# A change to a kernel

A Trainium2 kernel in raw Bass. Each change is traced through the code before it is run; then its result is given, and at the end why.

## The inputs

From the reference program:

~~~python
D_MODEL = 1024
BATCH = 1
SEQ = 1024
DEPTH = 2
DEC_BATCH = 8
DEC_SEQ = 4
PAST_LEN = 8192
PAGE_SIZE = 128
N_MIXERS = 2
BRANCH = D_MODEL
HEAD_DIM = 128
N_HEADS = BRANCH // HEAD_DIM
HEAD_DK = HEAD_DIM
HEAD_DV = HEAD_DIM
CONV_W = 3
HGRN_CHUNK = 64
N_CONV_LAYERS = (DEPTH + 1) // 2
N_HGRN_LAYERS = DEPTH // 2
RMS_EPS = 1e-6
LOG_F_FLOOR = -20.0
kernel_name = "hybrid_shortconv_hgrn2_decode_step"
_drawn_inputs = setup_inputs
def setup_inputs(seed: int = 0) -> dict:
    key = jax.random.key(seed)
    ks = jax.random.split(key, 11)
    E = BRANCH
    return {
        "x_prompt": jax.random.normal(ks[0], (BATCH, SEQ, D_MODEL), jnp.float32),
        "x_sample": jax.random.normal(ks[1], (DEC_BATCH, DEC_SEQ, D_MODEL), jnp.float32),
        "state_conv": jax.random.normal(ks[2], (N_CONV_LAYERS, DEC_BATCH, CONV_W - 1, E), jnp.float32),
        "state_hgrn": 0.5 * jax.random.normal(ks[3], (N_HGRN_LAYERS, DEC_BATCH, N_HEADS, HEAD_DK, HEAD_DV), jnp.float32),
        "norm_pre": 1.0 + 0.05 * jax.random.normal(ks[4], (DEPTH, D_MODEL), jnp.float32),
        "w_in": jax.random.normal(ks[5], (DEPTH, D_MODEL, 4 * E), jnp.float32) * D_MODEL ** -0.5,
        "conv_w": jax.random.normal(ks[6], (N_CONV_LAYERS, CONV_W, E), jnp.float32) * CONV_W ** -0.5,
        "hgrn_lb_logits": 0.5 * jax.random.normal(ks[7], (N_HGRN_LAYERS, E), jnp.float32),
        "hgrn_onorm": 1.0 + 0.05 * jax.random.normal(ks[8], (N_HGRN_LAYERS, HEAD_DV), jnp.float32),
        "w_out": jax.random.normal(ks[9], (DEPTH, E, D_MODEL), jnp.float32) * E ** -0.5,
        "norm_post": 1.0 + 0.05 * jax.random.normal(ks[10], (DEPTH, D_MODEL), jnp.float32),
    }
def setup_inputs(seed=0):
    import zlib
    import numpy as np
    out = dict(_drawn_inputs(seed))
    spreads = {}
    factors = {}
    for name, (base, spread) in spreads.items():
        noise = np.random.default_rng([zlib.crc32(name.encode()), seed]).standard_normal(out[name].shape)
        drawn = base * np.exp(spread * noise) if base else spread * noise
        out[name] = __import__('jax').numpy.asarray(drawn.astype(out[name].dtype))
    for name, factor in factors.items():
        out[name] = (out[name] * factor).astype(out[name].dtype)
    return out
~~~

## The kernel

This version passes the check below. Parts that the changes do not touch are left out, as marked.

~~~python
from contextlib import ExitStack
import concourse.bass as bass
from concourse import mybir
F32 = mybir.dt.float32
F32R = mybir.dt.float32r
U8 = mybir.dt.uint8
ALU = mybir.AluOpType
ACT = mybir.ActivationFunctionType
AX = mybir.AxisListType
P = 128
HP = P // 2
D = 1024
KT = D // P
NP = 1024
NB, NS = 8, 4
NSAMP = NB * NS
T = NP + NSAMP
CH = T // 3
NCH = 3
# ... lines 20 to 29 left out
HALF = D // 2
# ... lines 31 to 35 left out
PARTS = 4
class Events:
    def __init__(self, sem, names):
        self.sem, self.names = sem, list(names)
# ... lines 40 to 49 left out
    def at(self, round_, name):
        return round_ * len(self.names) + self.index[name] + 1
def build(nc, x_prompt, x_sample, state_conv, state_hgrn, norm_pre, w_in, conv_w, lb_logits, onorm,
          w_out, norm_post, y_prompt, y_sample, conv_p, conv_s, hgrn_p, hgrn_s):
    ctx = ExitStack()
    with ctx:
        def sb(name, shape, dt=F32):
            return ctx.enter_context(nc.sbuf_tensor(name, shape, dt))
        def sem(name):
            return ctx.enter_context(nc.semaphore(name))
        REG = 2 * KT * T
        SLOT = 2 * KH * HT
        reg_a = sb("reg_a", [P, REG], F32R)
        reg_b_at = nc.sbuf_base
        reg_b = sb("reg_b", [P, REG], F32R)
        ARENA = 11800
        arena_at = nc.sbuf_base
        arena = sb("arena", [P, ARENA])
        assert arena_at == reg_b_at + 4 * REG
        wsplit = sb("wsplit", [P, 2, 2, KT, P], F32R)
        wraw = sb("wraw", [P, 2, KT, P])
# ... lines 71 to 80 left out
        def wout_tile(reg, m):
            if m < 2:
                return [wsplit[:, m, i].rearrange("p k c -> p (k c)") for i in range(2)]
            at = 2 * (m - 2) * D
            return [reg[:, at + i * D:at + (i + 1) * D] for i in range(2)]
# ... lines 86 to 142 left out
        r_Q, r_f, r_q, r_kr, r_vr, r_g = [pl.take(T) for _ in range(6)]
# ... lines 144 to 148 left out
        r_tt = sb("r_tt", [P, T // 2])
# ... lines 150 to 158 left out
        r_o = r_kr
# ... lines 160 to 162 left out
        def rows_at(at):
            return arena[:, at:at + D]
        o_x = [rows_at(i * D) for i in range(3)]
        o_n = [rows_at((3 + i) * D) for i in range(2)]
        o_t = rows_at(5 * D + 224 + T)
        o_g = rows_at(8 * T + 64)
        o_tr = [rows_at(8 * T + 64 + (1 + i) * D) for i in range(2)]
        assert 8 * T + 64 + 3 * D <= ARENA
        y_smp = [rows_at(5 * D), o_tr[0]]
        STAGE_AT = (5 * D + 224 + T + D, 8 * T + 64 + 2 * D)
# ... lines 173 to 179 stand in the diff
        x_in = [sem(f"x_in{i}") for i in range(3)]
# ... lines 181 to 186 stand in the diff
                         + [f"b{g}{s}" for g in range(3) for s in "abc"]
                         + ["d0", "d1", "d2", "e0", "e1", "e2", "qb0", "as0"])
        S_AN = Events(sem("start_act_norm"), ["sq", "sd"])
        S_AT = Events(sem("start_act_split"), ["hi"])
        S_DN = Events(sem("start_dve_norm"), ["rs", "xn"])
        S_DT = Events(sem("start_dve_split"), ["ta", "tb"])
        S_LO = Events(sem("start_dve_lo"), ["lo"])
# ... lines 194 to 199 left out
        F_DVE = Events(sem("first_dve"), ["st", "cw", "a0", "a1", "a2", "last", "o"])
# ... lines 201 to 206 left out
        C_DVE = Events(sem("conv_dve"), [n.format("a") for n in PAIR] + ["u0", "u10", "u11", "st", "cw", "a0", "a1", "a2", "last"]
# ... lines 208 to 211 left out
        y_done, w_used, part_done, part_moved = sem("y_done"), sem("w_out_used"), sem("part_done"), sem("part_moved")
# ... lines 213 to 215 left out
        V_TR = Events(sem("turn_dve"), ["ga", "gb", "lo"])
        A_TR = Events(sem("turn_act"), ["hi"])
# ... lines 218 to 221 left out
        S_STG = Events(sem("sample_stage_act"), ["hi", "lo"])
# ... lines 223 to 225 left out
        PR = Events(sem("rec_pe"), ["vt", "dg", "kst", "L8", "L16", "us", "os", "L32", "L64",
                                    "kt", "u", "o0", "o1"])
        VR = Events(sem("rec_dve"), ["lb", "v3", "qc", "k", "fa", "f", "tt", "g4", "g3", "ri", "i3", "i2", "i1", "kq",
# ... lines 229 to 231 left out
        AR = Events(sem("rec_act"), ["gc", "vh", "vt", "kts", "os", "sqs", "kt", "sq0", "sq1", "sd"])
        pool_rec, pool_one, am_zero = sem("rec_pool"), sem("gate_ones"), sem("am_zero")
        E_ACT = Events(sem("last_head_act"), ["fa", "k", "qc"])
        ot_done, o_rdy, o_hi, o_lo = sem("ot_done"), sem("o_rdy"), sem("o_hi"), sem("o_lo")
# ... lines 236 to 241 left out
        NW2, NW3 = NW1 + KT, NW1 + 5 * KT
        LOADED = 2 * (KT - 1)
        G_IN2 = 4 * NQ
        G_OUT2 = G_IN2 + 4 * KT * NCH
# ... lines 246 to 250 left out
            return w[:, bass.ds(col, P)].rearrange("(k p) c -> p k c", p=P)
        def emptied(n):
            return n + 1
# ... lines 254 to 260 stand in the diff
        block = ctx.enter_context(nc.Block())
        @block.sync
        def _(sp):
            def load_w(n, src, slot, half, guard=True):
                if guard:
                    sp.wait_ge(w_lo, n - 1)
                sp.dma_start(wraw[:, slot], src).then_inc(w_in_s[slot], 16)
            def load_input(i):
                r = rows_of(i)
                src = x_prompt[0, i * P:(i + 1) * P, :] if i < 8 else x_sample.rearrange("b s d -> (b s) d")
                sp.dma_start(st_x[i % 3][0:r, :], src).then_inc(x_in[i % 3], 16)
            load_input(0)
            for src, row, n in ((norm_pre, PRE, 2), (norm_post, POST, 2), (conv_w[0], CW, 3), (lb_logits, LBL, 1)):
                sp.dma_start(st_vec[row:row + n * KT, :], src.rearrange("l (k p) -> (l k) p", p=P)).then_inc(vec_in, 16)
            sp.dma_start(st_vec[ONRM:ONRM + 1, :], onorm).then_inc(vec_in, 16)
            sp.dma_start(st_row[0:2 * NB, :], state_conv[0].rearrange("b w c -> (b w) c")).then_inc(cst_in, 16)
            for i in range(9):
                if i >= 3:
                    sp.wait_ge(S_DN.sem, S_DN.at(i - 3, "xn"))
                if i:
                    load_input(i)
                if i == 3:
                    load_w(0, wsrc(w_in[0], 0), 0, 0, False)
# ... lines 284 to 288 left out
            def load_pair(n, side, first=False):
                p = 2 * n + side
                for slot, t in ((0, 1 + 2 * side), (1, 2 * side)):
                    src = wsrc(w_in[0], n * P + (P + COL0[t]))
                    if first:
                        sp.wait_ge(w_lo, 3 + slot)
                    else:
                        sp.wait_ge(W_LO.sem, W_LO.at(p - 1, ("m4", "m3")[slot]))
                    sp.dma_start(wraw[:, slot], src).then_inc(w_in_s[slot], 16)
# ... lines 298 to 302 left out
            def wrows(w, k):
                return w[k * P:(k + 1) * P, :].rearrange("p (k c) -> p k c", k=KT)
# ... lines 305 to 307 left out
            def load_x(i):
                if i >= 3:
                    sp.wait_ge(V_PO.sem, V_PO.at(i - 3, "xn"))
                    sp.wait_ge(stored[i % 3], 16 * (i // 3))
                sp.dma_start(o_x[i % 3][0:rows_of(i), :], x_rows(i, False)).then_inc(xr_in[i % 3], 16)
            for k in range(KT):
                if k < 2:
                    sp.wait_ge(W_LO.sem, W_LO.at(LASTP, ("m4", "m3")[k]))
                load_w(NW1 + k, wrows(w_out[0], k), k % 2, None, k >= 2)
            sp.wait_ge(tail_act, 2)
            sp.dma_start(conv_p[0, 0], c_last18[0:2, :]).then_inc(cout, 16)
            sp.dma_start(conv_s[0].rearrange("b w c -> (b w) c"), c_last18[2:18, :]).then_inc(cout, 16)
            sp.wait_ge(oc_lo, KT)
            sp.wait_ge(cout, 32)
            sp.dma_start(o_g, norm_post[0:1, :].broadcast_to([P, D])).then_inc(g_in, 16)
            QC, FC, VC, ZC = 0, D, 2 * D, 3 * D
            for i in range(TT):
                if i == 0:
                    for first in range(3):
                        load_x(first)
                    load_w(NW2, wsrc(w_in[1], VC), 0, None)
                    load_w(NW2 + 1, wsrc(w_in[1], QC), 1, None)
                sp.wait_ge(V_PO.sem, V_PO.at(i, "x1"))
                sp.dma_start(x1_dram[i * P:i * P + rows_of(i), :], o_x[i % 3][0:rows_of(i), :]).then_inc(stored[i % 3], 16)
                if i + 3 < TT:
                    load_x(i + 3)
            load_w(NW2 + 2, wsrc(w_in[1], FC), 0, None)
            with sp.Fori(1, KT) as j:
# ... lines 336 to 343 stand in the diff
            sp.wait_ge(sp_out, KT * 16)
            sp.wait_ge(o_lo, KT)
            def load_x1(n):
                i = ORDER2[n]
                if n >= 3:
                    sp.wait_ge(stored[n % 3], 48 + 16 * (n // 3))
                sp.dma_start(o_x[n % 3][0:rows_of(i), :], x1_dram[i * P:i * P + rows_of(i), :]).then_inc(xr_in[n % 3], 16)
            load_x1(0)
            sp.dma_start(o_g, norm_post[1:2, :].broadcast_to([P, D])).then_inc(g_in, 16)
            load_x1(1)
            load_x1(2)
            for n in range(TT):
                i = ORDER2[n]
                if n == TT - 1:
                    sp.wait_ge(first_half_x, 1)
                    sp.dma_start(x_rows(i, True)[:, 0:HALF], o_x[n % 3][0:rows_of(i), 0:HALF]).then_inc(stored[n % 3], 16)
                    sp.wait_ge(V_P2.sem, V_P2.at(n, "x"))
                    sp.dma_start(x_rows(i, True)[:, HALF:], o_x[n % 3][0:rows_of(i), HALF:]).then_inc(stored[n % 3], 16)
                    continue
                sp.wait_ge(V_P2.sem, V_P2.at(n, "x"))
                sp.dma_start(x_rows(i, True), o_x[n % 3][0:rows_of(i), :]).then_inc(stored[n % 3], 16)
                if n + 3 < TT:
                    load_x1(n + 3)
            sp.wait_ge(cout, 32)
            for i in range(3):
                sp.wait_ge(stored[i], 96 + 16 * (i == (TT - 1) % 3))
        @block.gpsimd
        def _(pool):
# ... lines 372 to 407 left out
            def spread_v(h):
                pool.wait_ge(VR.sem, VR.at(h, "tt"))
                if h:
                    pool.wait_ge(ot_done, h)
                ones = arena[:, 0:2 * T].rearrange("p (g b n) -> p g b n", g=2, n=B8)[:, :, :, B4 - 1]
                pool.memset(ones, 1.0).then_inc(pool_one, 1)
                pool.wait_ge(VR.sem, VR.at(h, "kq"))
                pool.memset(r_am, 0.0).then_inc(am_zero, 1)
                pool.wait_ge(VR.sem, VR.at(h, "vs"))
                pool.tensor_tensor(kv_stk[0:STK, 0:NB * P].rearrange("p (b v) -> p b v", b=NB),
# ... lines 418 to 439 stand in the diff
            pe.wait_ge(vec_in, 5 * 16)
            nc.tensor.transpose(bank[7][:, 0:65], st_vec[0:65, :], ident[0:65, 0:65]).then_inc(K_PE, 1)
            pe.wait_ge(cst_in, 16)
            for k in range(KT):
                mm = nc.tensor.transpose(bank[6][:, k * 16:(k + 1) * 16], st_row[0:16, k * P:(k + 1) * P],
                                         ident[0:16, 0:16])
                if k < NQ:
                    mm.then_inc(bank_free[k], 1)
# ... lines 448 to 461 left out
            def group(b, w, src, c, use, mid=None):
                pe.wait_ge(bank_free[b], emptied(use))
# ... lines 464 to 470 left out
                mm.then_inc(proj_done, 1)
            def slot(i):
                return [wsplit[:, i, 0], wsplit[:, i, 1]]
            def first_group(g):
                t, q = (g % 2, g // 2) if g < 2 * NQ else (g // NQ, g % NQ)
                b = J0_BANK[g % 4]
                pe.wait_ge(bank_free[g % 4], emptied(g // 4))
                pe.wait_ge(w_lo, t + 1)
                pe.wait_ge(S_LO.sem, S_LO.at(q, "lo"))
# ... lines 480 to 486 left out
                mm.then_inc(proj_done, 1)
# ... lines 488 to 557 left out
            pe.wait_ge(C_DVE.sem, C_DVE.at(KT - 2, "last"))
# ... lines 559 to 566 left out
            def sample_products(k, halves_, w, src, layer, start, stop):
                own = slice(NP, T)
                pe.wait_ge(S_STG.sem, S_STG.at(layer, "lo"))
                for b, half in halves_:
# ... lines 571 to 574 left out
                    def low():
                        return nc.tensor.matmul(bank[b][0:NSAMP, :], src[0][:, k, own], w[1][:, cols],
                                                start=False, stop=stop, skip_group_check=True)
# ... lines 578 to 584 left out
            def products(k, halves_, w, src, i, start, stop):
                r = rows_of(i)
                if i == TT - 1:
                    return sample_products(k, halves_, w, src, 0 if src is o0 else 1, start, stop)
                for side, terms in ((0, (0, 1)), (1, (0,))):
                    for b, half in halves_:
                        for wi in terms:
                            mm = nc.tensor.matmul(bank[b][0:r, :], src[side][:, k, i * P:i * P + r],
                                                  w[wi][:, half * HALF:(half + 1) * HALF],
                                                  start=(start and side == 0 and wi == 0), stop=(stop and side == 1))
                return mm
# ... lines 596 to 639 left out
            h1, o1 = planes(reg_a), planes(reg_b)
            def tokens(c, n=P):
                return slice(c * P, c * P + n)
            def level(h, m):
# ... lines 644 to 649 left out
                else:
                    for i in range(2 * CK):
                        at, rows = i * HP, slice(i % 2 * HP, (i % 2 + 1) * HP)
# ... lines 653 to 661 left out
            def rec(h, s, last):
# ... lines 663 to 673 left out
                    nc.tensor.transpose(bank[7][0:STK, 128:256], r_vt[:, CK * P:CK * P + STK], ident[:, :]).then_inc(PR.now("vt"), 1)
                elif s == 3:
                    pe.wait_ge(VR.sem, VR.at(h, "vs"))
                    for i in range(2 * CK):
                        at, rows = i * HP, slice(i % 2 * HP, (i % 2 + 1) * HP)
# ... lines 679 to 686 left out
                elif s == 6:
# ... lines 688 to 692 left out
                    pe.wait_ge(AR.sem, AR.at(h, "vt"))
# ... lines 694 to 696 left out
                    mm.then_inc(PR.now("us"), 1)
# ... lines 698 to 706 left out
                    mm.then_inc(PR.now("os"), 1)
# ... lines 708 to 713 left out
                elif s == 8:
# ... lines 715 to 717 left out
                    mm.then_inc(PR.now("kt"), 1)
                elif s == 9:
                    pe.wait_ge(AR.sem, AR.at(h, "kt"))
# ... lines 721 to 723 left out
                    mm.then_inc(PR.now("u"), 1)
                elif s == 10:
                    pe.wait_ge(VR.sem, VR.at(h, f"s{CK - 1}"))
                    for c in range(CK):
# ... lines 728 to 731 left out
                        if c % 4 == 3:
                            mm.then_inc(PR.now(f"o{c // 4}"), 1)
            def tile(n, s, use):
                pe.wait_ge(w_lo, n + 1)
                for c in range(NCH):
                    yield lambda c=c, mid=None: group(c, slot(s), h1, c, use, mid)
            for n, (i, c) in enumerate(FIRST):
                pe.wait_ge(w_lo, NW2 + i + 1)
                if i == 0:
                    pe.wait_ge(V_TR.sem, V_TR.at((2, 5, 8)[c], "lo"))
# ... lines 742 to 745 left out
            def iteration(j, last):
                base = NW2 - 1 + 4 * j
                for t in range(4):
                    runs = list(tile(base + t, (1 + t) % 2, bank_use(base + t)))
                    for c in range(NCH):
                        runs[c](mid=(lambda: rec(j - 1, MID, last)) if 3 * t + c == 7 else None)
                        rec(j - 1, 3 * t + c, last)
# ... lines 753 to 790 stand in the diff
            for n, i in enumerate(ORDER2):
                b = 2 * (n % 4)
                where = ((b, 0), (b + 1, 1))
# ... lines 794 to 797 left out
                if n == TT - 1:
                    for half in range(2):
                        for k in range(KT):
                            mm = products(k, where[half:half + 1], wout_tile(reg_a, k), o1, i, k == 0, k == KT - 1)
                        mm.then_inc(y_done, 1)
                    continue
                if i >= PARTS:
                    for k in range(KT - 1):
                        products(k, where, wout_tile(reg_a, k), o1, i, k == 0, False)
                if n == 0:
                    pe.wait_ge(o_lo, KT)
                    pe.wait_ge(w_lo, NW3 + KT)
                products(KT - 1, where, wout_tile(reg_a, KT - 1), o1, i, i < PARTS, True).then_inc(y_done, 1)
        @block.scalar
        def _(act):
            A = nc.scalar.activation
            def split_hi(s, half, used, dst=None):
                act.wait_ge(w_in_s[s], (half + LOADED) * 16)
                act.wait_ge(proj_done, used)
                A(wsplit[:, s, 0] if dst is None else dst, wraw[:, s], ACT.Copy).then_inc(w_hi, 1)
            def normalise(i):
# ... lines 819 to 825 left out
                A(small[0:r, 16 + i:17 + i], small[0:r, i:i + 1], ACT.Sqrt, bias=eps[0:r, :],
                  scale=1.0 / D).then_inc(S_AN.now("sd"), 1)
            def first_hi(t):
                act.wait_ge(w_in_s[t % 2], 16 * (t // 2 + 1))
                if t >= 2:
                    act.wait_ge(proj_done, 2 * NQ - 1 + t % 2)
                A(wsplit[:, t % 2, 0], wraw[:, t % 2], ACT.Copy).then_inc(w_hi, 1)
            def token_hi(q):
# ... lines 834 to 837 left out
                ins.then_inc(S_AT.now("hi"), 1)
            us = c_u[:, UL:].rearrange("p (b s) -> p b s", b=NB)
            def first_v(q):
                act.wait_ge(proj_done, 2 * q + 1)
# ... lines 842 to 846 left out
                ins.then_inc(bank_free[b], 1)
# ... lines 848 to 1025 left out
                        act.wait_ge(VR.sem, VR.at(h, "qc"))
# ... lines 1027 to 1064 left out
            def rec(h, s, last):
# ... lines 1066 to 1075 left out
                elif s == 1:
                    if last is None:
                        act.wait_ge(V_TR.sem, V_TR.at(TT - 1, "lo"))
# ... lines 1079 to 1081 left out
                    act.wait_ge(PR.sem, PR.at(h, "vt"))
                    A(v_stk[0:STK, :], bank[7][0:STK, P:2 * P], ACT.Copy).then_inc(AR.now("vh"), 1)
                    for half in range(2):
                        ins = A(r_vt[:, half * 512:(half + 1) * 512], bank[5 + half][:, :], ACT.Copy)
                    ins.then_inc(AR.now("vt"), 1)
                    if last is not None:
                        turn_hi(last)
                elif s == 5:
                    act.wait_ge(PR.sem, PR.at(h, "kst"))
                    act.wait_ge(pool_rec, h + 1)
                    A(kv_stk[0:STK, CK * P:], bank[7][0:STK, 0:P], ACT.Copy).then_inc(AR.now("kts"), 1)
                elif s == 6:
                    act.wait_ge(PR.sem, PR.at(h, "os"))
                    A(r_os[:, :], bank[7][:, 0:P], ACT.Copy).then_inc(AR.now("os"), 1)
                    act.wait_ge(AR.sem, AR.at(h, "os"))
                    A(bank[7][:, P:2 * P], r_os[:, :], ACT.Square,
                      accum_out=small[:, CK:CK + 1]).then_inc(AR.now("sqs"), 1)
# ... lines 1099 to 1101 left out
                elif s == 8:
                    act.wait_ge(PR.sem, PR.at(h, "kt"))
                    for half in range(2):
                        ins = A(r_kt[:, half * 512:(half + 1) * 512], bank[5 + half][:, :], ACT.Copy)
                    ins.then_inc(AR.now("kt"), 1)
                elif s == 10:
                    act.wait_ge(PR.sem, PR.at(h, "o1"))
                    for half in range(2):
                        A(r_sq[:, half * 512:(half + 1) * 512], bank[3 + half][:, :], ACT.Square).then_inc(AR.now(f"sq{half}"), 1)
                    act.wait_ge(VR.sem, VR.at(h, "r1"))
                    A(small[:, 16:17 + CK], small[:, 0:CK + 1], ACT.Sqrt, bias=eps[:, :], scale=1.0 / P).then_inc(AR.now("sd"), 1)
# ... lines 1113 to 1115 left out
            for n, (i, c) in enumerate(FIRST):
                if n == 6:
                    for k in range(3):
                        act.wait_ge(stored[k], 48)
                    act.wait_ge(V_TR.sem, V_TR.at(TT - 1, "lo"))
                if n:
                    evac("vqf"[i], c, G_IN2 + n + 1, None)
                if n == 4:
                    split_hi(0, (NW2 + 2) // 2 + 1, G_IN2 + 5)
                if n == 5:
                    split_hi(1, (NW2 + 3) // 2 + 1, G_IN2 + 6)
            def iteration(j, last):
                for t, kind in enumerate("qzvf"):
                    for c in range(NCH):
                        if c == 0:
                            split_hi(t % 2, 2 * j + (NW2 + t) // 2 + 1, G_IN2 - 3 + 3 * t + 12 * j)
                        evac(kind, c, G_IN2 - 3 + 3 * t + c + 1 + 12 * j, j - 1)
                        rec(j - 1, 3 * t + c, last)
            iteration(1, None)
            with act.Fori(2, KT) as j:
                iteration(j, j - 2)
# ... lines 1137 to 1166 stand in the diff
                i = ORDER2[n]
                r = rows_of(i)
                if n >= 2:
                    act.wait_ge(V_P2.sem, V_P2.at(n - 2, "ms"))
# ... lines 1171 to 1174 left out
                for half in range(2):
                    act.wait_ge(y_done, TT + n + 1 + (half if n == TT - 1 else 0))
                    if i < PARTS:
                        act.wait_ge(V_Y.sem, V_Y.at(i, f"y{half}"))
                    if i == TT - 1:
                        act.wait_ge(S_SUM.sem, S_SUM.at(1, f"y{half}"))
                        src = y_smp[1][:, half * HALF:(half + 1) * HALF]
                    else:
                        src = o_part(i, half) if i < PARTS else bank[2 * (n % 4) + half]
                    square(src[0:r, :], o_n[n % 2][:, half * HALF:(half + 1) * HALF], A_P2,
# ... lines 1185 to 1193 left out
        def _(dve):
            V = nc.vector
            def split_lo(count, s, dst=None, hi=None):
                dve.wait_ge(w_hi, count)
                d, h = (wsplit[:, s, 1], wsplit[:, s, 0]) if dst is None else (dst, hi)
                V.tensor_tensor(d, wraw[:, s], h.bitcast(F32), ALU.subtract).then_inc(w_lo, 1)
# ... lines 1200 to 1205 left out
            V.tensor_tensor(st_lb[:, 0], cst[:, LBL:LBL + KT], cst[:, LBL:LBL + KT], ALU.subtract).then_inc(K_DVE, 1)
# ... lines 1207 to 1215 left out
            def token_lo(q):
                dve.wait_ge(S_AT.sem, S_AT.at(q, "hi"))
# ... lines 1218 to 1310 left out
            def block_lo(p, *names):
                for name in names:
                    dve.wait_ge(W_HI.sem, W_HI.at(p, name))
                    hi, lo = w_block(name)
# ... lines 1315 to 1362 left out
            def conv_o_lo(k):
                dve.wait_ge(oc_hi, k + 1)
                hi, lo = planes(reg_a)
                V.tensor_tensor(lo[:, k], o_raw[:, k * T:(k + 1) * T], hi[:, k].bitcast(F32), ALU.subtract).then_inc(oc_lo, 1)
            def out_lo(k):
                hi, lo = [w.rearrange("p (k c) -> p k c", k=KT) for w in wout_tile(reg_b, k)]
                split_lo(NW1 + k + 1, k % 2, lo, hi)
# ... lines 1370 to 1455 left out
            def scaled_y(n, r, V_ev, A_ev, sources, x_ready, split=False):
                for half in range(2):
# ... lines 1458 to 1460 left out
                    part = slice(half * HALF, (half + 1) * HALF)
# ... lines 1462 to 1470 left out
                part = slice(HALF if split else 0, D)
# ... lines 1472 to 1477 left out
                    dve.wait_ge(A_TR.sem, A_TR.at(i - 2, "hi"))
                    dve.wait_ge(V_TR.sem, V_TR.at(i - 2, "lo"))
# ... lines 1480 to 1488 left out
                dve.wait_ge(A_TR.sem, A_TR.at(i, "hi"))
# ... lines 1490 to 1521 left out
            def level(h, m):
                dve.wait_ge(VR.sem, VR.at(h, f"u{m // 2}"))
                dve.wait_ge(PR.sem, PR.at(h, f"L{m}"))
# ... lines 1525 to 1537 left out
                elif m >= 32:
                    for i in range(64 // m):
                        rows, cols = slice(2 * i * m, (2 * i + 1) * m), slice((2 * i + 1) * m, (2 * i + 2) * m)
# ... lines 1541 to 1553 left out
            def prepare(h, final=False):
                V.tensor_copy(lbh[:, :].unsqueeze(2), lb[:, :, bass.ds(h, 1)]).then_inc(VR.now("lb"), 1)
                for c in range(NCH):
                    dve.wait_ge(bank_free[c], emptied(bank_use(NW2) + 3 + 4 * h))
                V.tensor_copy(r_vt[:, CK * P:CK * P + STK].rearrange("p (g t) -> p g t", g=3),
                              r_vr[:, NP:].unsqueeze(1).broadcast_to([P, 3, NSAMP])).then_inc(VR.now("v3"), 1)
                if final:
                    dve.wait_ge(E_ACT.sem, E_ACT.at(0, "fa"))
                else:
                    V.tensor_copy(r_Q, r_q).then_inc(VR.now("qc"), 1)
                    dve.wait_ge(VR.sem, VR.at(h, "lb"))
                    V.tensor_scalar(r_K, r_kr, lbh[:, 1:2], None, ALU.mult).then_inc(VR.now("k"), 1)
                    V.tensor_scalar(r_f, r_f, lbh[:, 1:2], lbh[:, 0:1], ALU.mult, ALU.add).then_inc(VR.now("fa"), 1)
                    dve.wait_ge(VR.sem, VR.at(h, "fa"))
                V.tensor_scalar(r_f, r_f, F_FLOOR, None, ALU.max).then_inc(*VR.many(*(("qc", "k", "fa", "f") if final else ("f",))))
                dve.wait_ge(VR.sem, VR.at(h, "f"))
                V.tensor_tensor(r_tt[:, :], every(r_f, 2, 0), every(r_f, 2, 1), ALU.mult).then_inc(VR.now("tt"), 1)
            def gate(h):
                dve.wait_ge(ot_done, h + 1)
                for a, b, src in ((0, 512, bank[5][:, :]), (512, NP, bank[6][:, :])):
                    V.scalar_tensor_tensor(r_o[:, a:b], src, cst[:, ONRM:ONRM + 1], r_g[:, a:b], ALU.mult, ALU.mult)
                grouped = bank[7][:, 256:256 + P].rearrange("p (g n) -> p g n", g=NG)[:, :, 0:GR]
                V.scalar_tensor_tensor(r_o[:, NP:].rearrange("p (g n) -> p g n", g=NG), grouped, cst[:, ONRM:ONRM + 1],
                                       r_g[:, NP:].rearrange("p (g n) -> p g n", g=NG), ALU.mult, ALU.mult).then_inc(o_rdy, 1)
            def turn_lo(h):
# ... lines 1579 to 1591 stand in the diff
                    V.tensor_tensor(gq[7], t2, t3, ALU.mult).then_inc(VR.now("g4"), 1)
                    V.tensor_tensor(gk[0], f1, t1, ALU.mult)
                    V.tensor_tensor(gq[6], f6, t2, ALU.mult).then_inc(VR.now("g3"), 1)
                    dve.wait_ge(VR.sem, VR.at(h, "g3"))
# ... lines 1596 to 1602 left out
                    V.tensor_tensor(gq[2], gq[1], f2, ALU.mult).then_inc(VR.now("i2"), 1)
                    dve.wait_ge(VR.sem, VR.at(h, "i2"))
                    V.tensor_tensor(gk[4], gk[5], f5, ALU.mult).then_inc(VR.now("i1"), 1)
                elif s == 1:
# ... lines 1607 to 1612 stand in the diff
                    third = slice(2 * NSAMP, 3 * NSAMP)
                    V.tensor_tensor(v_stk[third, :], bank[7][third, P:2 * P], v_stk[third, :].bitcast(F32),
                                    ALU.subtract).then_inc(VR.now("vl"), 1)
                    V.tensor_copy(r_vt[0:NSAMP, CK * P:], bank[7][0:NSAMP, P:2 * P]).then_inc(VR.now("vs"), 1)
                    if last is not None and not final:
                        turn_lo(last)
                elif s == 3:
                    dve.wait_ge(PR.sem, PR.at(h, "dg"))
# ... lines 1621 to 1647 left out
                elif 5 <= s <= 6:
                    if s == 5:
                        dve.wait_ge(AR.sem, AR.at(h, "kts"))
                        second = slice(NSAMP, 2 * NSAMP)
                        V.tensor_tensor(kv_stk[second, CK * P:], bank[7][second, 0:P],
                                        kv_stk[second, CK * P:].bitcast(F32), ALU.subtract).then_inc(VR.now("kl"), 1)
# ... lines 1654 to 1659 stand in the diff
                    tot = r_tt[:, NP // 2:].rearrange("p (b two) -> p b two", two=2)[:, :, 0]
                    V.tensor_tensor(st, st, tot.unsqueeze(2).broadcast_to([P, NB, P]), ALU.mult).then_inc(VR.now("ss"), 1)
                    dve.wait_ge(VR.sem, VR.at(h, "ss"))
# ... lines 1663 to 1666 left out
                elif s == 9:
                    dve.wait_ge(PR.sem, PR.at(h, "u"))
# ... lines 1669 to 1679 left out
                elif s == 10:
                    for half in range(2):
                        dve.wait_ge(AR.sem, AR.at(h, f"sq{half}"))
                        V.tensor_reduce(small[:, 4 * half:4 * half + 4], r_sq[:, half * 512:(half + 1) * 512]
                                        .rearrange("p (c v) -> p c v", c=4), AX.X, ALU.add).then_inc(VR.now(f"r{half}"), 1)
                    dve.wait_ge(AR.sem, AR.at(h, "sd"))
# ... lines 1686 to 1694 left out
            def evac(kind, c, j):
                sig, buf = (q_sig, r_q) if kind == "q" else (z_sig, r_g)
                cols = slice(c * CH, (c + 1) * CH)
                dve.wait_ge(sig, 3 * j + (c + 1))
                V.scalar_tensor_tensor(buf[:, cols], buf[:, cols], QSCALE if kind == "q" else 1.0, bank[c][:, 0:CH],
                                       ALU.mult, ALU.mult).then_inc(bank_free[c], 1)
# ... lines 1701 to 1707 left out
            def iteration(j, last):
                prepare(j - 1)
                for t, kind in enumerate("qzvf"):
                    for c in range(NCH):
# ... lines 1712 to 1715 left out
                        rec(j - 1, 3 * t + c, last)
                        if c == 0:
                            split_lo(4 * j + (NW2 + t + 1), t % 2)
            iteration(1, None)
# ... lines 1720 to 1728 stand in the diff
            for n, i in enumerate(ORDER2):
                r = rows_of(i)
                if n:
# ... lines 1732 to 1735 left out
                if i < PARTS:
                    dve.wait_ge(y_done, TT + n + 1)
                    dve.wait_ge(part_moved, 2 * i + 2)
                    for half in range(2):
                        V.tensor_tensor(o_part(i, half), o_part(i, half), sources[half][:, :],
                                        ALU.add).then_inc(V_Y.now(f"y{half}"), 1)
                    sources = [o_part(i, half) for half in range(2)]
                scaled_y(n, r, V_P2, A_P2, sources, 48 + 16 * (n // 3 + 1), n == TT - 1).then_inc(V_P2.now("x"), 1)
_INS = ["x_prompt", "x_sample", "state_conv", "state_hgrn", "norm_pre", "w_in", "conv_w", "hgrn_lb_logits",
        "hgrn_onorm", "w_out", "norm_post"]
_OUTS = [(1, NP, D), (NB, NS, D), (1, 1, 2, D), (1, NB, 2, D), (1, 1, KT, P, P), (1, NB, KT, P, P)]
# ... lines 1747 to 1761 left out
~~~

## The check

Each version is built for the chip and then run in the instruction-level simulator with its race detector on. The run must end, and the outputs must be finite and agree with the reference within bounds. A version can fail by a data race, a semaphore race, a deadlock, NaN or inf, wrong values, a read of memory that it has not written, or a refusal by the build. The simulator fills memory that was never written with NaN and refuses most reads of bytes that still belong to an earlier tile. The race detector takes semaphore waits and drains, with what follows from them, as order. Queue order serves between TensorE's matmuls and transposes, except in the row-tile case below; on another engine it does not order a compute instruction's write after an earlier compute instruction's read, whatever the distance. It also counts as data races, when nothing orders them, two engines on one PSUM bank and 32-partition quadrant, reads included; two matmuls from different row tiles of one tiling mode into one bank and quadrant; and two Pool instructions in which different Q7 cores both read or both write the same 16 partitions, the cores being counted from each operand's start partition. A wait on an engine's compute instruction covers its earlier compute instructions. Most reads of SBUF or PSUM bytes last written under another tensor's name are refused, padding included.

## Change 1, to the kernel above

~~~diff
--- before.py
+++ after.py
@@ -173,7 +173,7 @@
         stage = [nc.alloc_sbuf_tensor_at(f"sample_stage{i}", [P, 2 * KT * NSAMP], F32R, offset=arena_at + 4 * at)
                  for i, at in enumerate(STAGE_AT)]
         def o_part(i, half):
-            rows = (r_q, r_vr, wraw[:, 0].rearrange("p k c -> p (k c)"), wraw[:, 1].rearrange("p k c -> p (k c)"))[i]
+            rows = (wraw[:, 0].rearrange("p k c -> p (k c)"), wraw[:, 1].rearrange("p k c -> p (k c)"), r_q, r_vr)[i]
             return rows[:, half * HALF:(half + 1) * HALF]
         bank = [ctx.enter_context(nc.psum_tensor(f"bank{i}", [P, 512], F32)) for i in range(8)]
         x1_dram = nc.dram_tensor("x1_scratch", (T, D), F32, kind="Internal").ap()
@@ -181,6 +181,7 @@
         vec_in, cst_in = sem("vec_in"), sem("cst_in")
         w_in_s = [sem(f"w_loaded{i}") for i in range(2)]
         w_hi, w_lo = sem("w_hi"), sem("w_lo")
+        out_in_q, out_in_v, out_in_f = sem("w_out_in_q"), sem("w_out_in_v"), sem("w_out_in_f")
         proj_done = sem("proj_done")
         bank_free = [sem(f"bank_free{i}") for i in range(4)]
         pool_ev = Events(sem("pool_ev"), ["id0", "id"] + [f"m{m}{s}" for m in MASKED for s in "abc"]
@@ -254,7 +255,11 @@
         def bank_use(n):
             return n - KT
         MID = 6.5
-        SPLIT_OUT = {3: (1, 2), 4: (3,), 5: (4,), 6: (5,), 7: (6,), 8: (7,)}
+        OUT_RAW = (wraw[:, 0], wraw[:, 1], *[r[:, 0:D].rearrange("p (k c) -> p k c", k=KT) for r in (r_q, r_vr, r_f)],
+                   wraw[:, 0], wraw[:, 1], r_q[:, 0:D].rearrange("p (k c) -> p k c", k=KT))
+        SLOT0, SLOT1 = (NW3 // 2 + 1 + LOADED) * 16, ((NW3 + 1) // 2 + 1 + LOADED) * 16
+        OUT_LANDED = ((w_in_s[0], SLOT0), (w_in_s[1], SLOT1), (out_in_q, 16), (out_in_v, 16), (out_in_f, 16),
+                      (w_in_s[0], SLOT0 + 16), (w_in_s[1], SLOT1 + 16), (out_in_q, 32))
         def rows_of(i):
             return P if i < CK else NSAMP
         FIRST = ((0, 0), (0, 1), (1, 0), (1, 1), (0, 2), (1, 2), (2, 0), (2, 1), (2, 2))
@@ -336,8 +341,23 @@
                 for t, col in enumerate((QC, ZC - P, VC, FC)):
                     load_w(NW2 - 1 + t + j * 4, wsrc(w_in[1], j * P + col), (1 + t) % 2, None)
             load_w(NW3 - 1, wsrc(w_in[1], ZC + (KT - 1) * P), 1, None)
-            for k in range(KT):
-                load_w(NW3 + k, wrows(w_out[1], k), k % 2, None)
+            def load_out(k):
+                sp.dma_start(OUT_RAW[k], wrows(w_out[1], k)).then_inc(OUT_LANDED[k][0], 16)
+            for k in range(2):
+                sp.wait_ge(w_lo, NW3 - 1 + k)
+                load_out(k)
+            sp.wait_ge(E_ACT.sem, E_ACT.at(0, "qc"))
+            load_out(2)
+            sp.wait_ge(w_lo, NW3 + 1)
+            load_out(5)
+            sp.wait_ge(PR.sem, PR.at(KT - 1, "vt"))
+            load_out(3)
+            sp.wait_ge(VR.sem, VR.at(KT - 1, "i1"))
+            sp.wait_ge(AR.sem, AR.at(KT - 1, "gc"))
+            load_out(4)
+            for k in (6, 7):
+                sp.wait_ge(w_lo, NW3 + k - 4)
+                load_out(k)
             for i in range(3):
                 sp.wait_ge(stored[i], 48)
             sp.wait_ge(s0_out, KT * 16)
@@ -418,22 +438,8 @@
                                    v_stk[0:STK, :].bitcast(F32).unsqueeze(1).broadcast_to([STK, NB, P]),
                                    bmask[0:STK, :].unsqueeze(2).broadcast_to([STK, NB, P]),
                                    ALU.mult).then_inc(pool_rec, 1)
-            def out_lo(k):
-                hi, lo = [w.rearrange("p (k c) -> p k c", k=KT) for w in wout_tile(reg_a, k)]
-                pool.wait_ge(w_lo, NW3 + k)
-                pool.wait_ge(w_hi, NW3 + k + 1)
-                pool.tensor_tensor(lo, wraw[:, k % 2], hi.bitcast(F32), ALU.subtract).then_inc(w_lo, 1)
-            for h in range(KT - 1):
+            for h in range(KT):
                 spread_v(h)
-            out_lo(0)
-            spread_v(KT - 1)
-            out_lo(1)
-            out_lo(2)
-            pool.wait_ge(o_hi, KT - 1)
-            at = (KT - 2) * 2 * T
-            pool.tensor_tensor(reg_b[:, at + T:at + 2 * T], r_o, reg_b[:, at:at + T].bitcast(F32), ALU.subtract).then_inc(o_lo, 1)
-            for k in range(3, KT):
-                out_lo(k)
         @block.tensor
         def _(pe):
             pe.wait_ge(pool_ev.sem, pool_ev.at(0, "id"))
@@ -753,38 +759,77 @@
             iteration(1, None)
             with pe.Fori(2, KT) as j:
                 iteration(j, j - 2)
-            def part(n, ks):
-                if ks[0] == 0:
-                    if n >= NCH:
-                        pe.wait_ge(part_moved, n - 2)
-                    else:
+            HH, LH, HL = (0, 0), (1, 0), (0, 1)
+            PART_BANK = (0, 1, 2, 3, 0, 1, 2, 0)
+            def terms(n, k, which):
+                i, half = n // 2, n % 2
+                for side, wi in which:
+                    mm = nc.tensor.matmul(bank[PART_BANK[n]][:, :], o1[side][:, k, i * P:(i + 1) * P],
+                                          wout_tile(reg_a, k)[wi][:, half * HALF:(half + 1) * HALF],
+                                          start=(k == 0 and (side, wi) == HH), stop=False, skip_group_check=True)
+                return mm
+            def high(k, which=(HH, LH)):
+                pe.wait_ge(w_hi, NW3 + k + 1)
+                if LH in which:
+                    pe.wait_ge(o_lo, k + 1)
+                else:
+                    pe.wait_ge(o_hi, k + 1)
+                for n in range(NCH):
+                    if k == 0:
                         pe.wait_ge(bank_free[n], emptied(bank_use(NW3)))
-                for k in ks:
-                    mm = products(k, ((n % 3, n % 2),), wout_tile(reg_a, k), o1, n // 2, k == 0, k == KT - 2)
-                if ks[-1] == KT - 2:
-                    mm.then_inc(part_done, 1)
-            def first_parts(*ks):
-                for k in ks:
-                    pe.wait_ge(w_lo, NW3 + k + 1)
+                    terms(n, k, which)
+            def low(k, which=(HL,)):
+                pe.wait_ge(w_lo, NW3 + k + 1)
+                if LH in which:
                     pe.wait_ge(o_lo, k + 1)
-                    for n in range(NCH):
-                        part(n, (k,))
-            others = tuple(range(KT - 1))
-            FILL = {3: (0, 1), 4: (2,), 5: (3,), 6: (4,), 7: (6,)}
-            FILL2 = {9: (3,), 10: (4, 5), 11: (6, 7)}
+                for n in range(NCH):
+                    mm = terms(n, k, which)
+                    if k == KT - 2:
+                        mm.then_inc(part_done, 1)
+            def part(n, moved):
+                pe.wait_ge(part_moved, moved)
+                for k in range(KT - 1):
+                    mm = terms(n, k, (HH, HL, LH))
+                mm.then_inc(part_done, 1)
             runs = list(tile(NW3 - 1, 1, bank_use(NW3 - 1)))
-            for s in range(12):
-                if s < 2:
-                    runs[s]()
-                if s == 7:
-                    rec(KT - 1, MID, KT - 2)
-                    first_parts(5)
-                rec(KT - 1, s, KT - 2)
-                if s == 1:
-                    runs[2]()
-                first_parts(*FILL.get(s, ()))
-                for n in FILL2.get(s, ()):
-                    part(n, others)
+            H = KT - 1
+            for s in range(2):
+                runs[s]()
+                rec(H, s, KT - 2)
+            runs[2]()
+            high(0)
+            low(0)
+            rec(H, 3, KT - 2)
+            for k in (1, 2):
+                high(k)
+                low(k)
+            high(3)
+            high(4)
+            rec(H, 5, KT - 2)
+            high(5)
+            rec(H, 6, KT - 2)
+            high(6, (HH,))
+            rec(H, MID, KT - 2)
+            low(3)
+            rec(H, 7, KT - 2)
+            pe.wait_ge(VR.sem, VR.at(H, "c32"))
+            for k in range(KT - 2):
+                terms(3, k, (HH, LH, HL) if k < 4 else (HH, LH))
+            terms(3, KT - 2, (HH,))
+            low(4)
+            low(5)
+            low(KT - 2, (LH, HL))
+            for k in (4, 5):
+                terms(3, k, (HL,))
+            terms(3, KT - 2, (LH, HL)).then_inc(part_done, 1)
+            part(4, 1)
+            rec(H, 8, KT - 2)
+            part(5, 2)
+            rec(H, 9, KT - 2)
+            part(6, 3)
+            pe.wait_ge(part_moved, 4)
+            rec(H, 10, KT - 2)
+            part(7, 5)
             pe.wait_ge(part_moved, 2 * PARTS - 1)
             turn_output(KT - 1)
             pe.wait_ge(part_moved, 2 * PARTS)
@@ -1137,30 +1182,38 @@
             def move_parts(first, last):
                 for n in range(first, last):
                     act.wait_ge(part_done, n + 1)
-                    A(o_part(n // 2, n % 2), bank[n % 3][:, :], ACT.Copy).then_inc(part_moved, 1)
+                    A(o_part(n // 2, n % 2), bank[(0, 1, 2, 3, 0, 1, 2, 0)[n]][:, :], ACT.Copy).then_inc(part_moved, 1)
             def split_out(k):
-                split_hi(k % 2, (NW3 + k) // 2 + 1, G_OUT2, wout_tile(reg_a, k)[0].rearrange("p (k c) -> p k c", k=KT))
+                act.wait_ge(*OUT_LANDED[k])
+                act.wait_ge(proj_done, G_OUT2 if k else G_OUT2 - 3)
+                A(wout_tile(reg_a, k)[0].rearrange("p (k c) -> p k c", k=KT), OUT_RAW[k], ACT.Copy).then_inc(w_hi, 1)
             act.wait_ge(VR.sem, VR.at(KT - 1, "lb"))
             for c in range(NCH):
                 act.wait_ge(bank_free[c], emptied(bank_use(NW2) + 3 + 4 * (KT - 1)))
             A(r_f, r_f, ACT.Identity, bias=lbh[:, 0:1], scale=lbh[:, 1:2]).then_inc(E_ACT.now("fa"), 1)
+            split_out(0)
             A(r_K, r_kr, ACT.Identity, scale=lbh[:, 1:2]).then_inc(E_ACT.now("k"), 1)
             A(r_Q, r_q, ACT.Copy).then_inc(E_ACT.now("qc"), 1)
-            split_hi(0, NW3 // 2 + 1, G_OUT2 - 3)
-            for s in range(12):
-                rec(KT - 1, s, KT - 2)
-                if s == 1:
-                    for c in range(NCH):
-                        act.wait_ge(proj_done, G_OUT2 - 3 + c + 1)
-                        A(r_g[:, c * CH:(c + 1) * CH], bank[c][:, 0:CH], ACT.Silu).then_inc(bank_free[c], 1)
-                if s == 8:
-                    move_parts(0, 3)
-                for k in SPLIT_OUT.get(s, ()):
-                    split_out(k)
-                if s == 10:
-                    move_parts(3, 4)
+            H = KT - 1
+            for s in range(2):
+                rec(H, s, KT - 2)
+            for c in range(NCH):
+                act.wait_ge(proj_done, G_OUT2 - 3 + c + 1)
+                A(r_g[:, c * CH:(c + 1) * CH], bank[c][:, 0:CH], ACT.Silu).then_inc(bank_free[c], 1)
+            for k in range(1, 7):
+                split_out(k)
+            rec(H, 5, KT - 2)
+            split_out(7)
+            rec(H, 6, KT - 2)
+            move_parts(0, 3)
+            rec(H, 7, KT - 2)
+            move_parts(3, 4)
             act.wait_ge(w_lo, NW3 + KT)
-            move_parts(4, 2 * PARTS)
+            move_parts(4, 5)
+            rec(H, 8, KT - 2)
+            move_parts(5, 7)
+            rec(H, 10, KT - 2)
+            move_parts(7, 8)
             turn_hi(KT - 1)
             act.wait_ge(o_lo, KT)
             def squares_2(n):
@@ -1579,13 +1632,15 @@
                 dve.wait_ge(o_hi, h + 1)
                 V.tensor_tensor(reg_b[:, bass.ds(h * 2 * T + T, T)], r_o, reg_b[:, bass.ds(h * 2 * T, T)].bitcast(F32),
                                 ALU.subtract).then_inc(o_lo, 1)
+            def out2_lo(k):
+                hi, lo = [w.rearrange("p (k c) -> p k c", k=KT) for w in wout_tile(reg_a, k)]
+                dve.wait_ge(w_hi, NW3 + k + 1)
+                V.tensor_tensor(lo, OUT_RAW[k], hi.bitcast(F32), ALU.subtract).then_inc(w_lo, 1)
             def rec(h, s, last, final=False):
                 f1, f2, f5, f6, f7 = [every(r_f, B8, i) for i in (1, 2, 5, 6, 7)]
                 t1, t2, t3 = [every(r_tt[:, :], B4, i) for i in (1, 2, 3)]
                 gk, gq = [[every(g, B8, i) for i in range(B8)] for g in (r_gk, r_gq)]
                 if s == 0:
-                    if final:
-                        dve.wait_ge(E_ACT.sem, E_ACT.at(0, "qc"))
                     if last is not None:
                         gate(last)
                     dve.wait_ge(VR.sem, VR.at(h, "tt"))
@@ -1607,6 +1662,8 @@
                     dve.wait_ge(VR.sem, VR.at(h, "i1"))
                     dve.wait_ge(AR.sem, AR.at(h, "gc"))
                     dve.wait_ge(pool_one, h + 1)
+                    if final:
+                        dve.wait_ge(E_ACT.sem, E_ACT.at(0, "qc"))
                     V.tensor_tensor(r_kq, r_kq, arena[:, 0:2 * T], ALU.mult).then_inc(VR.now("kq"), 1)
                     dve.wait_ge(PR.sem, PR.at(h, "vt"))
                     dve.wait_ge(AR.sem, AR.at(h, "vh"))
@@ -1654,6 +1711,10 @@
                     level(h, 1 << (s - 2))
                 elif s == 7:
                     level(h, 32)
+                    if final:
+                        turn_lo(last)
+                        for k in (4, 5, 6):
+                            out2_lo(k)
                     dve.wait_ge(PR.sem, PR.at(h, "us"))
                     dve.wait_ge(VR.sem, VR.at(h, "u2"))
                     st = r_s.rearrange("p (b v) -> p b v", b=NB)
@@ -1720,9 +1781,12 @@
             with dve.Fori(2, KT) as j:
                 iteration(j, j - 2)
             prepare(KT - 1, True)
+            out2_lo(0)
+            OUT_AFTER = {1: (1, 2), 6: (3,), 7: (7,)}
             for s in range(12):
                 rec(KT - 1, s, KT - 2, True)
-            dve.wait_ge(o_lo, KT - 1)
+                for k in OUT_AFTER.get(s, ()):
+                    out2_lo(k)
             gate(KT - 1)
             turn_lo(KT - 1)
             dve.wait_ge(g_in, 32)
~~~

### Trace

1. Hunks in order.
- `o_part`: the four row buffers change order; parts 0 and 1 now use wraw[0] and wraw[1], parts 2 and 3 use r_q and r_vr.
- Three semaphores are new: out_in_q, out_in_v, out_in_f.
- `SPLIT_OUT` goes; `OUT_RAW`, `SLOT0`, `SLOT1` and `OUT_LANDED` come in.
- sync: the eight w_out[1] loads go to wraw[0], wraw[1], r_q, r_vr, r_f, wraw[0], wraw[1], r_q, behind new waits.
- gpsimd: `out_lo` and the o_lo subtract of head 6 leave Pool.
- tensor: the last head is interleaved with `high`, `low`, `terms` and `part`, on banks (0,1,2,3,0,1,2,0).
- scalar: `split_out` has a new form; `split_out(0)` now sits between E_ACT "fa" and "k"; `move_parts` is rescheduled.
- vector: `out2_lo` is new; the E_ACT "qc" wait moves from the start of s == 0 to s == 1, before "kq"; turn_lo(last) and the lo of 4, 5, 6 go into s == 7; the wait for o_lo >= 7 before gate(7) goes.

2. Landing counts. The old split_hi(k % 2, (NW3+k)//2+1) waited for (that + LOADED)*16. For k = 0 and 1 these are SLOT0 and SLOT1. Loads 5 and 6 each add 16 on those slots, after loads 0 and 1, so SLOT0+16 and SLOT1+16 are right. r_q sees 16, then 32. Load 5 is issued only after w_lo >= NW3+1, which is out2_lo(0), itself behind hi(0). Two DMAs of one slot are never in flight together. Closed.

3. Raw buffers. wraw[0] for k = 0: w_lo >= NW3-1 is the old guard. wraw[1] for k = 1: w_lo >= NW3, also the old guard. Load 6 overwrites wraw[1] after w_lo >= NW3+2, so out2_lo(1) is complete. Load 7 overwrites r_q after w_lo >= NW3+3, so out2_lo(2) is complete. Load 2 overwrites r_q after E_ACT "qc", which is completion of `A(r_Q, r_q, ACT.Copy)`. Load 3 overwrites r_vr after PR "vt", the transposes of v. The DVE read of r_vr is "v3"; PE's transpose of r_vt depends on it, though the PE wait itself is left out. Load 4 overwrites r_f after VR "i1", whose instruction is the last printed read of f5, and after AR "gc". Closed on the printed lines.

4. w_lo has one producer now. DVE order: out2_lo(0) after prepare; 1, 2 after s = 1; 3 after s = 6; 4, 5, 6 inside s = 7; 7 after s = 7. Each out2_lo(k) waits w_hi >= NW3+k+1, and ACT makes hi in order 0..7. Counts and tiles agree.

5. Is there a cycle? ACT runs split 1..6 before its rec 5. Split 5 needs load 5, behind w_lo NW3+1. Split 3 needs PR "vt", which PE reaches at rec 1. Split 4 needs "i1" and "gc". Split 6 needs w_lo NW3+2, which DVE gives after s = 1. PE's high(4) needs hi(4) only; high(6, HH) needs w_hi NW3+7 and o_hi 7. low(3) needs out2_lo(3) after DVE s = 6, and PE issued rec 6 earlier. low(6) needs out2_lo(6) and o_lo 7, both in DVE s = 7 behind level(h, 32). PE waits VR "c32" after rec 7; that event's producer is left out, but it belongs to that level by name. No cycle shows.

6. Parts and banks. n = 0..2 use banks 0..2; part_done becomes 3 at low(6). Part 3 uses bank 3 and gives 4. part(4, 1) uses bank 0 after part_moved 1; part(5, 2) bank 1 after 2; part(6, 3) bank 2 after 3; part(7, 5) bank 0 after 5. rec 10 uses banks 3 and 4 after part_moved 4. ACT moves 0..3 before `act.wait_ge(w_lo, NW3 + KT)`; their destinations are wraw[0] and wraw[1]. part_done 1 lies behind PE's wait for w_lo NW3+7, so out2_lo(5) and (6) have read wraw. Part 4 goes to r_q after w_lo NW3+8, so out2_lo(7) has read it. The reorder closes.

7. The moved wait. Which memory did the old `dve.wait_ge(E_ACT.sem, E_ACT.at(0, "qc"))` protect before `gate(last)`? In the last head ACT executes `A(r_K, r_kr, ACT.Identity, scale=lbh[:, 1:2])` with "k", then "qc". The kernel has `r_o = r_kr`. gate(6), called at s == 0, writes `V.scalar_tensor_tensor(r_o[:, a:b], ...)` for 0:512 and 512:1024, then r_o[:, NP:]. So DVE writes the bytes that ACT reads for r_K of head 7.

8. What orders that read before the write now? DVE's waits up to there:
- prepare(7, True): bank_free, E_ACT "fa", VR "f". "fa" precedes the r_kr read on ACT, so it says nothing of it.
- out2_lo(0): w_hi >= NW3+1, incremented by split_out(0). ACT issues split_out(0) before "k" as well.
- gate(6): `dve.wait_ge(ot_done, h + 1)`, value 7, from PE's output transposes of head 6.
The "qc" wait now comes in s == 1, after gate(6) is issued. The VR "qc" and "k" ticks do not help: in the final form they come from the r_f max on DVE through VR.many, not from ACT.

9. Could ot_done carry it? The body of turn_output is left out. Its work concerns head 6's output. PE before rec(7, 0) runs runs[0], which waits w_lo and bank_free[0], both satisfied by work before ACT "k". The printed waits on E_ACT are sync's before load 2 and DVE's two; no printed PE wait names it. AR "gc" of head 7 would cover "k", but DVE waits for it only at s == 1, and transposes of head 6's result have no need of it.

10. In ordinary heads the r_kr read is DVE's own "k", and prepare's later waits on VR "fa" and "f" cover it before gate. Only the last head moved the read to ACT, and the removed wait was its cover. In time the two also lie close: after w_hi NW3+1, ACT starts the 1056-element read while DVE runs out2_lo(0) over 1024 elements and then goes to gate. The Trainium skill says the engines run in parallel and synchronize only through semaphores, so nearness gives no order.

11. Other places: turn_lo(6) at DVE s = 7 waits o_hi 7 and reads r_o before gate(7) writes it. DVE queue order alone would not cover that read, but the later waits on PE results behind o_lo 7 do. The r_K write itself is still waited for at "kq".

12. Weighing: counts, buffers and schedule close on the printed lines. The write of r_o by gate(6) against ACT's read of r_kr has no semaphore path, on any schedule. It is met at the start of the last head, before any later doubt. The forecast is a data race on r_kr, with the remaining chance lying in an unseen PE wait inside turn_output.

Verdict before the run: it fails with a data race (chance of passing: 12 in 100).

### Result

The version failed with a data race.

~~~text
RaceCondition: Single-core race (core 0)
WRITE(arena) without proper synchronization with prior op READ(arena) which is Activation instruction #601, but this WRITE is only synchronized with Activation instructions through #600.
Prior Instruction I-5212 : ACT Activation out=[dt.float32@arena_set+2176:[[11800, 128], [1, 1056]]] in=[dt.float32@arena_set+6400:[[11800, 128], [1, 1056]], 0, dt.float32@lbh_set+1:[[2, 128], [1, 1]], 0] func=ActivationFunctionType.Identity  update:S[last_head_act]++1
Current Instruction I-6821 : DVE TensorScalarPtr wait:S[ot_done]>=7 out=[dt.float32@arena_set+6400:[[11800, 128], [1, 512]]] in=[dt.float32@bank5_set:[[512, 128], [1, 512]], dt.float32@cst_set+64:[[65, 128], [1, 1]], dt.float32@arena_set+8512:[[11800, 128], [1, 512]]] op0=AluOpType.mult reverse0=False op1=AluOpType.mult reverse1=False apply_transpose=False is_tensor_scalar_addr=False is_scalar_tensor_tensor=True is_tensor_tensor_scan=False negate_second_output=False 
~~~

## Trying a fix

Steps 7 and 8 found this fault. I-5212, Activation #601, is the "k" read of `r_kr` (arena 6400, 1056 elements); I-6821 is `gate(6)`'s first write there, covered only through #600. DVE needs E_ACT "k" before that gate; the later "qc" wait can stay.

~~~diff
--- before.py
+++ after.py
@@ -1643,4 +1643,6 @@
                 if s == 0:
                     if last is not None:
+                        if final:
+                            dve.wait_ge(E_ACT.sem, E_ACT.at(0, "k"))
                         gate(last)
                     dve.wait_ge(VR.sem, VR.at(h, "tt"))
~~~

The wait counts "k" itself, so all three writes of `gate(6)` follow the read of `r_kr`. ACT reaches "k" after `split_out(0)`, which needs nothing from that gate, so no cycle arises and no count changes. The "qc" wait before "kq" still guards `r_Q`. The main risk is a second fault that this race hid, in the new load and bank schedule, whose left-out lines cannot be checked; the printed lines favour a pass. Chance of passing: 77 in 100.

The patched version passed the check.

The pass confirms the forecast and, in the simulator (the patch was not run on a chip), the new loads, banks and waits beside it. The patch cures the fault: the wait for "k" orders the read before the overwrite. It gives up only the overlap of `gate(6)` with ScalarE up to "k"; `gate(6)` may still run beside "qc", as in change 1.

## Why change 1 failed

The rule that decides the case: engines run in parallel and synchronize only through semaphores, as the Trainium skill's architecture page states. Before the change, the "qc" wait at `s == 0` kept the writes of `gate(6)` behind the read of `r_kr`, because a wait on an engine's compute instruction covers its earlier compute instructions, "k" included. A chip has the same unordered overwrite, which would corrupt `r_K` if VectorE came first.

The trace in hindsight. The forecast was right. Steps 7 and 8 decided it: every wait that VectorE makes before `gate(6)` reaches ScalarE no further than `split_out(0)`. Step 9 rested on the left-out body of `turn_output`; the message closes it, since `ot_done` at 7 does not carry "k".

Step 11 holds on printed lines: `turn_lo` ends in `.then_inc(o_lo, 1)`, TensorE waits for `o_lo` at 7 in `low(KT - 2, (LH, HL))` before `rec(H, 9, KT - 2)` ticks PR "u", and VectorE waits for "u" at `s == 9`, before `gate(7)`. Step 5 is false in "PE's high(4) needs hi(4) only": `high` also waits for `o_lo` at 5, which earlier heads supply, so no cycle follows. Steps 3 and 5 also leaned on left-out PE waits and on the "c32" producer; the patched version's pass settles these in the simulator.

To carry over. When a change delays a wait on another engine, list every earlier instruction that the wait also covered, and check through aliases such as `r_o = r_kr` whether anything now ahead of it overwrites what they read, or reads or overwrites what they wrote, with no other wait to order the two.
